# Forward pass of a hybrid attention, state-space and feed-forward block stack

A Trainium2 kernel in raw Bass, and a series of changes to it. Each change is traced through the code, then its result is given.

The kernel keeps the activations X on chip and runs two mixer1 layers, then an even and an odd mixer, with six feed-forward blocks placed as plan_chunks lists them. SP streams weight chunks into the two slots of wa and wb, TensorE forms the products in the eight PSUM banks of PS, ScalarE evaluates activation functions such as Square, Ln, Exp and Silu, and VectorE does most of the remaining arithmetic. W0, W1, W2, QK, G and MIX are fixed buffers that successive steps reuse. Semaphores supply the ordering between engines: each compute engine keeps its own expected counts in upto, product waits for a chunk's prod_done count, and chain makes an engine wait for its own last instruction. norm_rope is shared by most steps and passes work around through nr_raw, nr_sq, nr_ms, nr_rs, nr_n, nr_rot and nr_done.

## The inputs

The reference program's inputs, by name, type and shape:

~~~text
x: float32 [1, 256, 1024]
positions: int32 [1, 256]
mix_norm_g: float32 [2, 1024]
w_in: float32 [2, 1024, 2660]
moba_qk_g: float32 [2, 2, 64]
mla_q_norm_g: float32 [2, 192]
mla_kv_norm_g: float32 [2, 128]
mla_w_uq: float32 [2, 192, 384]
mla_w_ukv: float32 [2, 128, 512]
mla_qk_g: float32 [2, 2, 96]
ssm_conv_w: float32 [2, 4, 512]
ssm_conv_b: float32 [2, 512]
ssm_dt_bias: float32 [2, 4]
ssm_a_log: float32 [2, 4]
ssm_d: float32 [2, 4]
ssm_norm_g: float32 [2, 256]
head_out_g: float32 [2, 3, 4, 64]
w_out: float32 [2, 1024, 1024]
ffn_norm_g: float32 [2, 1024]
ffn_w_in: float32 [2, 1024, 5632]
ffn_conv_w: float32 [2, 3, 5632]
ffn_conv_b: float32 [2, 5632]
ffn_w_out: float32 [2, 2816, 1024]
meta_tokens_2: float32 [16, 1024]
ffn1_norm_2: float32 [2, 1024]
ffn1_w_in_2: float32 [2, 1024, 5632]
ffn1_w_out_2: float32 [2, 2816, 1024]
mix_norm_2: float32 [2, 1024]
ffn2_norm_2: float32 [2, 1024]
ffn2_w_in_2: float32 [2, 1024, 5632]
ffn2_w_out_2: float32 [2, 2816, 1024]
ev_w_in_2: float32 [1, 1024, 5192]
ev_a_q_norm_2: float32 [1, 64]
ev_a_k_norm_2: float32 [1, 64]
ev_w_out_2: float32 [1, 1536, 1024]
od_w_in_2: float32 [1, 1024, 1280]
od_c_q_norm_2: float32 [1, 64]
od_c_k_norm_2: float32 [1, 64]
od_c_sinks_2: float32 [1, 8]
od_d_mix_2: float32 [1, 4, 128, 128]
od_d_scale_2: float32 [1, 512]
od_w_out_2: float32 [1, 1024, 1024]
~~~

## The kernel

This version passes the check below. Parts that the changes do not touch are left out, as marked.

~~~python
from collections import namedtuple
from contextlib import ExitStack
import numpy as np
import concourse.bass as bass
from concourse import mybir
F32 = mybir.dt.float32
I32 = mybir.dt.int32
ALU = mybir.AluOpType
ACT = mybir.ActivationFunctionType
AX = mybir.AxisListType
P = 128
D = 1024
KD = D // P
SEQ = 256
META = 16
TT = SEQ + META
DEPTH = 2
FF = 2816
KF = FF // P
FCH = 256
NFI = FF // FCH
OCH = 256
NFO = D // OCH
HD = 64
TOPK = min(256, SEQ // 4)
EPS = 1e-6
NEG = -1e30
TAKEN = -3e38
IN1 = 2660
TILES1 = [(0, 128), (128, 128)]
TILES2 = [(0, 80), (80, 128), (208, 64)]
NormPlan = namedtuple("NormPlan", "T n src ms dst gains rows width one over_tiles rot norm post")
SoftPlan = namedtuple("SoftPlan", "T tiles heads masks scale head0 sink copy_to")
SIGNALS = '''
    con_in par_in x_in pos_in mask_in swa_in wm_in0 wm_in1 out_written wa0 wa1 wb0 wb1
    dve_chain act_chain rope_ang rope_ready
    x_done squares sumsq rstd_ready h_ready
    prod_done silu_done act_done conv_init conv_done out_done
    nr_raw nr_sq nr_ms nr_rs nr_n nr_rot nr_done
    v_ready v_zero sub_done kr_ready qk_ready pv_done pv_copied
    sm_qk sm_nb sm_exp sm_p sm_pt sm_ptc
    sb_z sb_na sb_l sb_sp sb_tail sb_arg sb_e sb_a
    ssm_init ssm_conv ssm_xc ssm_na ssm_l ssm_dt ssm_tr ssm_cb ssm_arg ssm_e ssm_m ssm_y
    ix_logit ix_relu ix_acc ix_ready iw_ready picked_ready
    rt_s rt_m gate_ready dx_ready pool_y mix_ready'''
Signals = namedtuple("Signals", SIGNALS)
def plan_chunks():
    out, done = [], 0
    def add(source, width, steps):
        nonlocal done
        done += steps
        out.append((source, width, done))
    def ffn(f):
        for j in range(NFI):
            add(("ffn", f, j), KD * 2 * FCH, 2)
    mix = 0
    def mixer(widths):
        nonlocal mix
        for w in widths:
            add(("mix", mix), w, 1)
            mix += 1
    for l in range(DEPTH):
        mixer(MIX1)
        ffn(l)
    ffn(2)
    mixer(MIX_EVEN)
    ffn(3)
    ffn(4)
    mixer(MIX_ODD)
    ffn(5)
    return out
MIX1 = [KD * 512, KD * 512, KD * 420, KD * 512, KD * 512, KD * 256, KD * 512, KD * 512]
MIX_EVEN = [KD * 512] * 4 + [KD * 136] + [KD * 512] * 6 + [12 * 256] * 4
MIX_ODD = [KD * 512, KD * 384, KD * 512, 4 * 128, KD * 512, KD * 512]
WM = 2 * 384 + 4 * 96 + 256
# ... lines 76 to 82 left out
PC = columns([(f"{n}{l}", w) for l in range(DEPTH) for n, w in [
# ... lines 84 to 87 left out
CC = columns([("ident", 128), ("ones", 128), ("blk", 128), ("rot", 128), ("rot_mla", 128), ("later", 128),
# ... lines 89 to 93 left out
    def put(name, a):
        a = np.asarray(a, np.float32)
        c[:a.shape[0], CC[name]:CC[name] + a.shape[1]] = a
# ... lines 97 to 150 left out
def build_program(nc, wmix, wfi, wfo, wmla, params, consts, masks, xin, positions, out):
# ... lines 152 to 158 left out
    with ExitStack() as ctx:
        def sb(name, shape, dt=F32):
            return ctx.enter_context(nc.sbuf_tensor(name, shape, dt))
        PS = ctx.enter_context(nc.psum_tensor("PS", [P, 8, 512], F32))
# ... lines 163 to 165 left out
        X = sb("X", [P, KD, TT])
        H = sb("H", [P, KD, TT])
# ... lines 168 to 174 left out
        QK = sb("QK", [P, 8, TT])
        VP = sb("VP", [P, 3, 8, P])
        MIX = sb("MIX", [P, 12, TT])
        G = sb("G", [P, 8, TT])
# ... lines 179 to 181 left out
        PT = hidden[:, 0:12, :].rearrange("p (k h) t -> p k h t", k=3)
        PB = hidden[:, 12:16, :]
        IQ = hidden[:, 16:20, :]
        IK = hidden[:, 20, :]
        dts = hidden[0:4, 21, :]
        rawdt, dt_, acum = G[0:4, 0, :], G[0:4, 1, :], G[0:4, 2, :]
        ea = small[0:4, 0:1]
        ZS = G[:, 4:6, :]
        CQ, CKV, KR = G[:, 4:6, :], G[:, 6, :], G[:, 7, :]
        cols = small[:, 1:17]
        negmax = small[:, 17:21]
        rowsum = small[:, 21:25]
        sinkex = small[:, 25:29]
        iwc = small[:, 29:53]
        top8 = small[:, 53:61]
        S = Signals(*[ctx.enter_context(nc.semaphore(n)) for n in SIGNALS.split()])
        def C(name, width, rows=P):
            return con[0:rows, CC[name]:CC[name] + width]
        def A(name, i=0, rows=P):
            return par[0:rows, PC[name] + i:PC[name] + i + 1]
        ident, ones, blk = C("ident", P), C("ones", P), C("blk", P)
        def wat(slot, n, w):
            return wa[:, slot, 0:n * w].rearrange("p (k c) -> p k c", k=n)
        WA = (S.wa0, S.wa1)
        WB = (S.wb0, S.wb1)
        rope64 = (C("rot", P), rope[:, 0, :], rope[:, 1, :])
        rope_mla = (C("rot_mla", 96, 96), rope[0:96, 2, :], rope[0:96, 3, :])
        rope_ret = (C("rot", P), C("rcos", TT), C("rsin", TT))
        def norm_plan(T, n, src, ms, dst, gains=None, rows=P, width=P, one=None, over_tiles=False, rot=None,
                      norm=True, post=None):
            return NormPlan(T, n, src, ms, dst, gains, rows, width, ones if one is None else one, over_tiles, rot,
                            norm, post)
        def per_head(a, n):
            return a.unsqueeze(1).to_broadcast([a.shape[0], n, a.shape[1]])
        def moba_qk(l):
            return norm_plan(SEQ, 4, 0, 4, QK[:, 0:4, 0:SEQ], [A(f"mobaq{l}")] * 2 + [A(f"mobak{l}")] * 2,
                             width=HD, one=blk, rot=rope64)
        def head_norm(l, m):
            return norm_plan(SEQ, 2, 0, 4, MIX[:, 2 * m:2 * m + 2, 0:SEQ],
                             [A(f"headg{l}", 2 * m), A(f"headg{l}", 2 * m + 1)], width=HD, one=blk)
        def mla_cq(l):
            return norm_plan(SEQ, 2, 0, 4, CQ[0:96, :, 0:SEQ], [A(f"mlacq{l}", i, 96) for i in range(2)], rows=96,
                             width=192, over_tiles=True)
        def mla_ckv(l):
            return norm_plan(SEQ, 1, 2, 5, CKV[:, 0:SEQ].unsqueeze(1), [A(f"mlackv{l}")], width=128)
        def mla_qk(l, k):
            return norm_plan(SEQ, 4, 0, 4, QK[0:96, 4 * k:4 * k + 4, 0:SEQ], [A(f"mlak{l}" if k else f"mlaq{l}", 0, 96)] * 4,
                             rows=96, width=96, rot=rope_mla)
        def ssm_out(l):
            return norm_plan(SEQ, 2, W0[:, 0:2, 0:SEQ], 4, MIX[:, 6:8, 0:SEQ], [A(f"ssmg{l}", i) for i in range(2)],
                             width=256, over_tiles=True)
        def qk2(name, n, t0):
            return norm_plan(TT, n, 0, 4, QK[:, t0:t0 + n, :], [A(name)] * n, width=HD, one=blk)
        def ret_qk(k):
            return norm_plan(TT, 4, 0, 4, QK[:, 4 * k:4 * k + 4, :], rot=rope_ret, norm=False,
                             post=None if k else C("rq", 4 * TT).rearrange("p (m t) -> p m t", m=4))
        def ret_out(g):
            return norm_plan(TT, 4, 4, 0, MIX[:, 4 + 4 * g:8 + 4 * g, :], width=P, post=G[:, 4 * g:4 * g + 4, :])
        def soft_plan(T, tiles, heads, masks, scale, head0=0, sink=False, copy_to=None):
            return SoftPlan(T, tiles, heads, masks, scale, head0, sink, copy_to)
        def half(t, h):
            return QK[HD * (h % 2):HD * (h % 2) + HD, t, :]
        def soft1():
            return [C("softmask", 256)[:, P:2 * P], C("softmask", 256)]
        def moba_soft():
            return soft_plan(SEQ, TILES1, [(half(h // 2, h), half(2 + h // 2, h)) for h in range(4)], soft1(), HD ** -0.5)
        def mla_soft():
            return soft_plan(SEQ, TILES1, [(QK[0:96, h, :], QK[0:96, 4 + h, :]) for h in range(4)], soft1(), 96 ** -0.5)
        def dsa_soft(g):
            return soft_plan(TT, TILES2, [(half(h // 2, h), half(4 + h // 2, h)) for h in range(4 * g, 4 * g + 4)],
                             [picked[:, i, :] for i in range(3)], HD ** -0.5, 4 * g, copy_to=MIX[:, 2 * g:2 * g + 2, :])
        def swa_soft(g):
            return soft_plan(TT, TILES2, [(half(h // 2, h), half(4 + g, h)) for h in range(4 * g, 4 * g + 4)],
                             [mask[:, i, :] for i in range(3)], HD ** -0.5, 4 * g, sink=True,
                             copy_to=MIX[:, 2 * g:2 * g + 2, :])
        def counter():
            seen = {}
            def upto(s, n=1):
                seen[id(s)] = seen.get(id(s), 0) + n
                return seen[id(s)]
            return upto
        def chunk_counter():
            taken = [0]
            def take(n=1):
                taken[0] += n
                return taken[0] - n
# ... lines 268 to 270 left out
        def _(sp):
            sp.dma_start(X[:, :, META:TT], xin[:, 0:KD * SEQ].rearrange("p (k t) -> p k t", k=KD)).then_inc(S.x_in, 16)
            sp.dma_start(X[:, :, 0:META], xin[:, KD * SEQ:KD * TT].rearrange("p (k t) -> p k t", k=KD)).then_inc(S.x_in, 16)
            sp.dma_start(con[:], consts).then_inc(S.con_in, 16)
            sp.dma_start(par[:], params).then_inc(S.par_in, 16)
            sp.dma_start(posi[:], positions.to_broadcast([P, SEQ])).then_inc(S.pos_in, 16)
            sp.dma_start(mask[:].rearrange("p q t -> p (q t)"), masks[0]).then_inc(S.mask_in, 16)
            take = chunk_counter()
            take_b = chunk_counter()
            def slot_free(c):
                if c >= 2:
                    sp.wait_ge(S.prod_done, chunks[c - 2][2])
            def load_mix(n):
                for _ in range(n):
# ... lines 285 to 287 left out
                    src = wmix[mix_at[source[1]]:mix_at[source[1]] + P * width].rearrange("(p w) -> p w", p=P)
                    sp.dma_start(wa[:, c % 2, 0:width], src).then_inc(WA[c % 2], 16)
            def load_out(f, q):
                b = take_b()
                if b >= 2:
                    sp.wait_ge(S.out_done, 2 * (b - 1))
                sp.dma_start(wb[:, b % 2, :], wfo[f * NFO + q]).then_inc(WB[b % 2], 16)
            def load_ffn(f):
                load_out(f, 0)
                load_out(f, 1)
                c = take(NFI)
                done = chunks[c][2] - 2
                slot_free(c)
                with sp.Fori(0, NFI // 2) as i:
                    for s in range(2):
                        sp.wait_ge(S.prod_done, 4 * i + (done - 2 + 2 * s))
                        sp.dma_start(wa[:, (c + s) % 2, :], wfi[bass.ds(i * 2 + (f * NFI + s), 1)].rearrange(
                            "o p w -> (o p) w")).then_inc(WA[(c + s) % 2], 16)
                slot_free(c + NFI - 1)
                sp.dma_start(wa[:, (c + NFI - 1) % 2, :], wfi[f * NFI + NFI - 1]).then_inc(WA[(c + NFI - 1) % 2], 16)
                load_out(f, 2)
                load_out(f, 3)
            def load_mla(l, c_free):
                if l:
                    sp.wait_ge(S.prod_done, c_free)
                sp.dma_start(wm[:], wmla[l]).then_inc((S.wm_in0, S.wm_in1)[l], 16)
            load_mix(2)
            load_mla(0, 0)
# ... lines 316 to 322 left out
            load_ffn(3)
            sp.wait_ge(S.picked_ready, 3)
            sp.dma_start(mask[:].rearrange("p q t -> p (q t)"), masks[1]).then_inc(S.swa_in, 16)
            load_ffn(4)
            load_mix(len(MIX_ODD))
            load_ffn(5)
            sp.wait_ge(S.x_done, 1 + 2 * DEPTH + 3 * DEPTH)
            sp.dma_start(out, X[:, :, META:TT]).then_inc(S.out_written, 16)
            sp.wait_ge(S.out_written, 16)
        @block.tensor
        def _(pe):
# ... lines 334 to 338 left out
            def input_norm(T):
                pe.wait_ge(S.squares, upto(S.squares))
                for k in range(KD):
                    mm = pe.matmul(PS[:, 7, 0:T], ones, H[:, k, 0:T], start=k == 0, stop=k == KD - 1)
                mm.then_inc(S.sumsq, 1)
                pe.wait_ge(S.h_ready, upto(S.h_ready))
            def tiles(w, cuts, T, src=None, kt=KD, rows=P):
                src = H if src is None else src
# ... lines 347 to 358 left out
            def norm_rope(q):
                if q.norm:
                    pe.wait_ge(S.nr_sq, upto(S.nr_sq))
                    for i in range(q.n):
                        bank, first, last = (q.ms, i == 0, i == q.n - 1) if q.over_tiles else (q.ms + i, True, True)
                        mm = pe.matmul(PS[0:q.rows, bank, 0:q.T], q.one[0:q.rows, 0:q.rows], W1[0:q.rows, i, 0:q.T],
                                       start=first, stop=last)
                    mm.then_inc(S.nr_ms, 1)
                if q.rot:
                    pe.wait_ge(S.nr_n, upto(S.nr_n))
                    for i in range(q.n):
                        mm = pe.matmul(PS[0:q.rows, i, 0:q.T], q.rot[0], W2[0:q.rows, i, 0:q.T], start=True, stop=True)
                    mm.then_inc(S.nr_rot, 1)
                pe.wait_ge(S.nr_done, upto(S.nr_done))
# ... lines 373 to 380 left out
            def softmax(a):
                for qt, (q0, ql) in enumerate(a.tiles):
                    keys = q0 + ql
                    for h, (q, k) in enumerate(a.heads):
                        mm = pe.matmul(PS[0:ql, h, 0:keys], q[:, q0:q0 + ql], k[:, 0:keys], start=True, stop=True)
                    mm.then_inc(S.sm_qk, 1)
                    pe.wait_ge(S.sm_p, upto(S.sm_p))
                    if qt:
                        pe.wait_ge(S.sm_ptc, upto(S.sm_ptc))
                    for kt in range(qt + 1):
                        t0, tl = a.tiles[kt]
                        for h in range(4):
                            mm = pe.transpose(PS[0:tl, 4 + kt, h * P:h * P + ql], PB[0:ql, h, t0:t0 + tl],
                                              ident[0:ql, 0:ql])
                    mm.then_inc(S.sm_pt, 1)
                pe.wait_ge(S.sm_ptc, upto(S.sm_ptc))
                values(a.T, a.tiles, a.head0)
                if a.copy_to is not None:
                    pe.wait_ge(S.pv_copied, upto(S.pv_copied))
            def mixer1(l):
# ... lines 401 to 435 left out
                for kt in (1, 0):
                    R = SEQ - P * kt
# ... lines 438 to 549 left out
            def odd():
                input_norm(TT)
                c = take()
                tiles(wat(landed(c), KD, 512), [(P * i, P, i) for i in range(4)], TT).then_inc(S.prod_done, 1)
                norm_rope(qk2("odq", 4, 0))
                c = take()
                w = wat(landed(c), KD, 384)
                tiles(w, [(0, P, 0), (P, P, 1)], TT)
                tokens(w, 256, P, TILES2, [(7, 0), (7, P), (7, 2 * P)]).then_inc(S.prod_done, 1)
                norm_rope(qk2("odk", 2, 4))
                c = take()
                tiles(wat(landed(c), KD, 512), [(P * i, P, i) for i in range(4)], TT).then_inc(S.prod_done, 1)
                pe.wait_ge(S.v_ready, upto(S.v_ready))
                pe.wait_ge(S.dx_ready, upto(S.dx_ready))
                softmax(swa_soft(0))
                softmax(swa_soft(1))
                c = take()
                w = wat(landed(c), 4, P)
                pe.wait_ge(S.pool_y, upto(S.pool_y))
                for g in range(4):
                    mm = pe.matmul(PS[:, g, 0:TT], w[:, g, :], W2[:, g, :], start=True, stop=True)
                mm.then_inc(S.prod_done, 1)
                pe.wait_ge(S.mix_ready, upto(S.mix_ready))
                for j in range(2):
                    c = take()
                    tiles(wat(landed(c), KD, 512), [(P * i, P, 4 * j + i) for i in range(4)], TT, src=MIX
                          ).then_inc(S.prod_done, 1)
# ... lines 577 to 618 left out
        def _(act):
            upto, take = counter(), chunk_counter()
            acts = [4]
            def chain(ins):
                ins.then_inc(S.act_chain, 1)
                act.wait_ge(S.act_chain, upto(S.act_chain))
            def product(c):
                act.wait_ge(S.prod_done, chunks[c][2])
            def input_norm(T, t0):
                act.wait_ge(S.x_done, upto(S.x_done))
                act.activation(H[:, :, 0:T], X[:, :, t0:t0 + T], ACT.Square).then_inc(S.squares, 1)
                act.wait_ge(S.sumsq, upto(S.sumsq))
                chain(act.activation(rstd[:, 0:T], PS[:, 7, 0:T], ACT.Ln, bias=C("eps", 1), scale=1.0 / D))
                act.activation(rstd[:, 0:T], rstd[:, 0:T], ACT.Exp, scale=-0.5).then_inc(S.rstd_ready, 1)
            def norm_rope(q):
                if not q.norm:
                    return
                src = q.src
                if isinstance(q.src, int):
                    act.wait_ge(S.nr_raw, upto(S.nr_raw))
                    src = W0[0:q.rows, 0:q.n, 0:q.T]
                act.activation(W1[0:q.rows, 0:q.n, 0:q.T], src, ACT.Square).then_inc(S.nr_sq, 1)
                act.wait_ge(S.nr_ms, upto(S.nr_ms))
                m = 1 if q.over_tiles else q.n
                w = W1[0:q.rows, 0:m, 0:q.T]
                chain(act.activation(w, PS[0:q.rows, q.ms:q.ms + m, 0:q.T], ACT.Ln, bias=C("eps", 1, q.rows),
                                     scale=1.0 / q.width))
                act.activation(w, w, ACT.Exp, scale=-0.5).then_inc(S.nr_rs, 1)
            def softmax(a):
                for qt, (q0, ql) in enumerate(a.tiles):
                    keys = q0 + ql
                    act.wait_ge(S.sm_nb, upto(S.sm_nb))
                    for h in range(4):
                        ex = act.activation(PB[0:ql, h, 0:keys], PB[0:ql, h, 0:keys], ACT.Exp, bias=negmax[0:ql, h:h + 1],
                                            scale=a.scale, accum_out=rowsum[0:ql, h:h + 1])
                    if a.sink:
                        act.activation(sinkex[0:ql, :], sinkex[0:ql, :], ACT.Exp).then_inc(S.sm_exp, 1)
                    else:
                        ex.then_inc(S.sm_exp, 1)
                    act.wait_ge(S.sm_pt, upto(S.sm_pt))
                    for kt in range(qt + 1):
                        t0, tl = a.tiles[kt]
                        cp = act.copy(PT[0:tl, kt, :, q0:q0 + ql],
                                      PS[0:tl, 4 + kt, :].rearrange("p (h q) -> p h q", h=4)[:, :, 0:ql])
                    cp.then_inc(S.sm_ptc, 1)
            def mixer1(l):
                input_norm(SEQ, META)
                take()
                norm_rope(moba_qk(l))
                take()
                softmax(moba_soft())
                norm_rope(head_norm(l, 0))
                product(take())
                act.copy(KR[0:96, 0:SEQ], PS[0:96, 3, 0:SEQ])
                act.copy(rawdt[:, 0:SEQ], PS[0:4, 7, 0:SEQ]).then_inc(S.kr_ready, 1)
                norm_rope(mla_cq(l))
                norm_rope(mla_ckv(l))
                norm_rope(mla_qk(l, 0))
                norm_rope(mla_qk(l, 1))
                softmax(mla_soft())
                norm_rope(head_norm(l, 1))
                product(take())
                act.copy(QK[:, 0:4, 0:SEQ], PS[:, 0:4, 0:SEQ]).then_inc(S.qk_ready, 1)
                for kt in (1, 0):
                    R = SEQ - P * kt
                    w = W1[:, :, 0:R]
                    act.wait_ge(S.sb_na, upto(S.sb_na))
                    chain(act.activation(w, w, ACT.Exp))
                    act.activation(w, w, ACT.Ln, bias=1.0).then_inc(S.sb_l, 1)
                    act.wait_ge(S.sb_arg, upto(S.sb_arg))
                    act.activation(w, W0[:, :, 0:R], ACT.Exp).then_inc(S.sb_e, 1)
                norm_rope(head_norm(l, 2))
                product(take())
                product(take())
                act.activation(ZS[:, :, 0:SEQ], PS[:, 4:6, 0:SEQ], ACT.Silu)
                for n in range(4):
                    ins = act.activation(W0[:, n, 0:SEQ], PS[:, n, 0:SEQ], ACT.Identity, bias=A(f"ssmb{l}", n),
                                         scale=A(f"ssmw{l}", 4 * n + 3))
                ins.then_inc(S.ssm_init, 1)
                act.wait_ge(S.ssm_conv, upto(S.ssm_conv))
                act.activation(QK[:, 0:4, 0:SEQ], W0[:, :, 0:SEQ], ACT.Silu).then_inc(S.ssm_xc, 1)
                act.wait_ge(S.ssm_na, upto(S.ssm_na))
                chain(act.activation(dts[:, 0:SEQ], dts[:, 0:SEQ], ACT.Exp))
                act.activation(dts[:, 0:SEQ], dts[:, 0:SEQ], ACT.Ln, bias=1.0)
                act.activation(ea, A(f"alog{l}", 0, 4), ACT.Exp).then_inc(S.ssm_l, 1)
                for kt in range(2):
                    R = SEQ - P * kt
                    act.wait_ge(S.ssm_arg, upto(S.ssm_arg))
                    act.activation(W1[:, :, 0:R], W0[:, :, 0:R], ACT.Exp).then_inc(S.ssm_e, 1)
                act.wait_ge(S.ssm_y, upto(S.ssm_y))
                norm_rope(ssm_out(l))
                take(2)
            def even():
                input_norm(TT, 0)
                take()
                norm_rope(qk2("evq", 4, 0))
                take()
                norm_rope(qk2("evk", 4, 4))
                take()
                product(take())
                act.copy(IQ[:, :, :], PS[:, 0:4, 0:TT])
                product(take())
                act.copy(IK, PS[:, 4, 0:TT]).then_inc(S.ix_ready, 1)
                for qt, (q0, ql) in enumerate(TILES2):
                    for g in range(2):
                        act.wait_ge(S.ix_logit, upto(S.ix_logit))
                        if qt or g:
                            act.wait_ge(S.ix_acc, upto(S.ix_acc))
                        act.activation(W0[0:ql, :, 0:q0 + ql], PS[0:ql, 0:4, 0:q0 + ql], ACT.Relu).then_inc(S.ix_relu, 1)
                upto(S.ix_acc)
                softmax(dsa_soft(0))
                softmax(dsa_soft(1))
                take(2)
                take(2)
                for g in range(2):
                    product(take())
                    act.activation(G[:, 4 * g:4 * g + 4, :], PS[:, 4 * g:4 * g + 4, 0:TT], ACT.Silu).then_inc(S.gate_ready, 1)
                for g in range(2):
                    norm_rope(ret_out(g))
                take(4)
            def odd():
                input_norm(TT, 0)
                take()
                norm_rope(qk2("odq", 4, 0))
                take()
                norm_rope(qk2("odk", 2, 4))
                product(take())
                act.copy(IQ[:, :, :], PS[:, 0:4, 0:TT]).then_inc(S.dx_ready, 1)
                softmax(swa_soft(0))
                softmax(swa_soft(1))
                take(3)
            def ffn(T, t0, conv=None):
                input_norm(T, t0)
                c = take(NFI)
                done = chunks[c][2] - 2
                def pair(i, r):
                    act.wait_ge(S.prod_done, i + (done + r + 1))
                    act.wait_ge(S.act_done, i + (acts[0] + r - 1))
                    if conv is None:
                        act.activation(W0[:, r % 2, 0:T], PS[:, 2 * r, 0:T], ACT.Silu).then_inc(S.silu_done, 1)
                        return
                    for j in range(2):
                        at = PC[conv] + 4 * j
                        tap = par[:, bass.ds(i * 8 + (8 * r + at + 2), 1)]
                        bias = par[:, bass.ds(i * 8 + (8 * r + at + 3), 1)]
                        ins = act.activation(W1[:, 2 * (r % 2) + j, 0:T], PS[:, 2 * r + j, 0:T], ACT.Identity, bias=bias,
                                             scale=tap)
                    ins.then_inc(S.conv_init, 1)
                    act.wait_ge(S.conv_done, i + (convs[0] + r + 1))
                    act.activation(W0[:, r % 2, 0:T], W1[:, 2 * (r % 2), 0:T], ACT.Silu).then_inc(S.silu_done, 1)
                with act.Fori(0, NFI // 2) as i:
                    for r in range(4):
                        pair(4 * i, r)
                for r in range(2):
                    pair(KF - 2, r)
                acts[0] += KF
                if conv is not None:
                    convs[0] += KF
            convs = [0]
            act.wait_ge(S.par_in, 16)
            act.wait_ge(S.con_in, 16)
            act.wait_ge(S.rope_ang, 1)
            for j in range(2):
                act.activation(rope[:, 2 * j + 1, :], W1[:, j, 0:SEQ], ACT.Sin)
                ins = act.activation(rope[:, 2 * j, :], W2[:, j, 0:SEQ], ACT.Sin, bias=C("halfpi", 1), scale=-1.0)
            ins.then_inc(S.rope_ready, 1)
            upto(S.rope_ang)
            for l in range(DEPTH):
# ... lines 787 to 795 left out
        def _(dve):
            upto, take = counter(), chunk_counter()
            acts, convs, silus = [4], [0], [0]
            def chain(ins):
                ins.then_inc(S.dve_chain, 1)
                dve.wait_ge(S.dve_chain, upto(S.dve_chain))
            def product(c):
                dve.wait_ge(S.prod_done, chunks[c][2])
            def input_norm(T, t0, gain):
                dve.wait_ge(S.rstd_ready, upto(S.rstd_ready))
                for k in range(KD):
                    ins = dve.scalar_tensor_tensor(out=H[:, k, 0:T], in0=X[:, k, t0:t0 + T], scalar=A(gain, k),
                                                   in1=rstd[:, 0:T], op0=ALU.mult, op1=ALU.mult)
                ins.then_inc(S.h_ready, 1)
            def norm_rope(q):
                w0, w1, w2 = (w[0:q.rows, 0:q.n, 0:q.T] for w in (W0, W1, W2))
                tail = q.rot or q.post is not None
                if q.norm:
                    if isinstance(q.src, int):
                        dve.tensor_copy(w0, PS[0:q.rows, q.src:q.src + q.n, 0:q.T]).then_inc(S.nr_raw, 1)
                    dve.wait_ge(S.nr_rs, upto(S.nr_rs))
                    for i in range(q.n):
                        rs = W1[0:q.rows, 0 if q.over_tiles else i, 0:q.T]
                        o = (W2[0:q.rows, i, 0:q.T] if tail else q.dst[:, i, :])
                        if q.gains:
                            ins = dve.scalar_tensor_tensor(out=o, in0=W0[0:q.rows, i, 0:q.T], scalar=q.gains[i], in1=rs,
                                                           op0=ALU.mult, op1=ALU.mult)
                        else:
                            ins = dve.tensor_tensor(out=o, in0=W0[0:q.rows, i, 0:q.T], in1=rs, op=ALU.mult)
                else:
                    ins = dve.tensor_copy(w2, PS[0:q.rows, q.src:q.src + q.n, 0:q.T])
                if not tail:
                    ins.then_inc(S.nr_done, 1)
                    dve.wait_ge(S.nr_done, upto(S.nr_done))
                    return
                if q.rot:
                    ins.then_inc(S.nr_n, 1)
                    _, cos, sin = q.rot
                    dve.wait_ge(S.nr_rot, upto(S.nr_rot))
                    dve.tensor_tensor(out=w0, in0=w2, in1=per_head(cos, q.n), op=ALU.mult)
                    chain(dve.tensor_tensor(out=w1, in0=PS[0:q.rows, 0:q.n, 0:q.T], in1=per_head(sin, q.n), op=ALU.mult))
                    if q.post is None:
                        dve.tensor_tensor(out=q.dst, in0=w0, in1=w1, op=ALU.add).then_inc(S.nr_done, 1)
                        dve.wait_ge(S.nr_done, upto(S.nr_done))
                        return
                    chain(dve.tensor_tensor(out=w2, in0=w0, in1=w1, op=ALU.add))
                else:
                    chain(ins)
                dve.tensor_tensor(out=q.dst, in0=w2, in1=q.post, op=ALU.mult).then_inc(S.nr_done, 1)
                dve.wait_ge(S.nr_done, upto(S.nr_done))
            def softmax(a):
                for qt, (q0, ql) in enumerate(a.tiles):
                    keys = q0 + ql
                    pb = PB[0:ql, :, 0:keys]
                    dve.wait_ge(S.sm_qk, upto(S.sm_qk))
                    if qt:
                        dve.wait_ge(S.sm_pt, upto(S.sm_pt))
                    chain(dve.tensor_tensor(out=pb, in0=PS[0:ql, 0:4, 0:keys], in1=per_head(a.masks[qt][0:ql, 0:keys], 4),
                                            op=ALU.add))
                    chain(dve.tensor_reduce(out=negmax[0:ql, :], in_=pb, axis=AX.X, op=ALU.max))
                    if a.sink:
                        sk = par[0:ql, PC["sink"] + a.head0:PC["sink"] + a.head0 + 4]
                        chain(dve.tensor_scalar(negmax[0:ql, :], negmax[0:ql, :], a.scale, None, ALU.mult))
                        chain(dve.tensor_tensor(out=negmax[0:ql, :], in0=negmax[0:ql, :], in1=sk, op=ALU.max))
                        chain(dve.tensor_scalar(negmax[0:ql, :], negmax[0:ql, :], -1.0, None, ALU.mult))
                        dve.tensor_tensor(out=sinkex[0:ql, :], in0=negmax[0:ql, :], in1=sk, op=ALU.add).then_inc(S.sm_nb, 1)
                    else:
                        dve.tensor_scalar(negmax[0:ql, :], negmax[0:ql, :], -a.scale, None, ALU.mult).then_inc(S.sm_nb, 1)
                    dve.wait_ge(S.sm_exp, upto(S.sm_exp))
                    if a.sink:
                        chain(dve.tensor_tensor(out=rowsum[0:ql, :], in0=rowsum[0:ql, :], in1=sinkex[0:ql, :], op=ALU.add))
                    chain(dve.reciprocal(rowsum[0:ql, :], rowsum[0:ql, :]))
                    dve.tensor_tensor(out=pb, in0=pb, in1=rowsum[0:ql, :].unsqueeze(2).to_broadcast([ql, 4, keys]),
                                      op=ALU.mult).then_inc(S.sm_p, 1)
                upto(S.sm_pt)
                if a.copy_to is not None:
                    dve.wait_ge(S.pv_done, upto(S.pv_done))
                    dve.tensor_copy(a.copy_to, PS[:, 0:2, 0:a.T]).then_inc(S.pv_copied, 1)
            def copy_heads(rows, kt, head0, n, src):
                s = src.rearrange("p (h d) -> p h d", h=n)
                dve.tensor_copy(VP[0:rows, kt, head0:head0 + n:2, 0:HD], s[:, 0:n:2, :])
                return dve.tensor_copy(VP[0:rows, kt, head0 + 1:head0 + n:2, HD:P], s[:, 1:n:2, :])
            def mixer1(l):
# ... lines 879 to 882 left out
                for kt in range(2):
                    ins = copy_heads(P, kt, 0, 8, PS[:, 4 + kt, :])
                ins.then_inc(S.v_ready, 1)
                softmax(moba_soft())
                dve.wait_ge(S.pv_done, upto(S.pv_done))
                norm_rope(head_norm(l, 0))
                product(take())
                norm_rope(mla_cq(l))
                norm_rope(mla_ckv(l))
                dve.wait_ge(S.sub_done, upto(S.sub_done))
                norm_rope(mla_qk(l, 0))
                dve.wait_ge(S.sub_done, upto(S.sub_done))
                norm_rope(mla_qk(l, 1))
                dve.wait_ge(S.sub_done, upto(S.sub_done))
                for kt in range(2):
                    ins = copy_heads(P, kt, 0, 4, PS[:, 4 + kt, 0:256])
                ins.then_inc(S.v_ready, 1)
                softmax(mla_soft())
                dve.wait_ge(S.pv_done, upto(S.pv_done))
                norm_rope(head_norm(l, 1))
                take()
                for kt in (1, 0):
                    R = SEQ - P * kt
                    w0, w1 = W0[:, :, 0:R], W1[:, :, 0:R]
                    sp_ = (W2 if kt == 0 else QK[:, 4:8, :])[:, :, 0:R]
                    strict = per_head(C("strict", SEQ)[:, 0:R], 4)
                    dve.wait_ge(S.sb_z, upto(S.sb_z))
                    chain(dve.tensor_scalar(w0, PS[:, 0:4, 0:R], HD ** -0.5, None, ALU.mult))
                    dve.scalar_tensor_tensor(out=w1, in0=w0, scalar=-1.0, in1=w0, op0=ALU.mult,
                                             op1=ALU.min).then_inc(S.sb_na, 1)
                    dve.wait_ge(S.sb_l, upto(S.sb_l))
                    chain(dve.scalar_tensor_tensor(out=sp_, in0=w0, scalar=0.0, in1=w1, op0=ALU.max, op1=ALU.add))
                    dve.tensor_tensor(out=sp_, in0=sp_, in1=strict, op=ALU.mult).then_inc(S.sb_sp, 1)
                    chain(dve.scalar_tensor_tensor(out=w0, in0=w0, scalar=0.0, in1=w1, op0=ALU.min, op1=ALU.subtract))
                    dve.wait_ge(S.sb_tail, upto(S.sb_tail))
                    for j in range(2):
                        ins = dve.tensor_tensor(out=W0[:, 2 * j:2 * j + 2, 0:R], in0=W0[:, 2 * j:2 * j + 2, 0:R],
                                                in1=PS[:, 4 + j, 0:2 * R].rearrange("p (h t) -> p h t", h=2),
                                                op=ALU.subtract)
                    ins.then_inc(S.sb_arg, 1)
                    dve.wait_ge(S.sb_e, upto(S.sb_e))
                    dve.tensor_tensor(out=PT[:, kt, :, P * kt:SEQ], in0=w1, in1=strict, op=ALU.mult).then_inc(S.sb_a, 1)
                    dve.wait_ge(S.sb_a, upto(S.sb_a))
                dve.wait_ge(S.pv_done, upto(S.pv_done))
                norm_rope(head_norm(l, 2))
                take(2)
                chain(dve.tensor_scalar(rawdt[:, 0:SEQ], rawdt[:, 0:SEQ], A(f"dtb{l}", 0, 4), None, ALU.add))
                dve.scalar_tensor_tensor(out=dts[:, 0:SEQ], in0=rawdt[:, 0:SEQ], scalar=-1.0, in1=rawdt[:, 0:SEQ],
                                         op0=ALU.mult, op1=ALU.min).then_inc(S.ssm_na, 1)
                dve.wait_ge(S.ssm_init, upto(S.ssm_init))
                for s in range(1, 4):
                    for n in range(4):
# ... lines 935 to 937 left out
                    if s < 3:
                        chain(ins)
                ins.then_inc(S.ssm_conv, 1)
                dve.wait_ge(S.ssm_l, upto(S.ssm_l))
                chain(dve.scalar_tensor_tensor(out=dt_[:, 0:SEQ], in0=rawdt[:, 0:SEQ], scalar=0.0, in1=dts[:, 0:SEQ],
                                               op0=ALU.max, op1=ALU.add))
                chain(dve.tensor_scalar(dts[:, 0:SEQ], dt_[:, 0:SEQ], ea, -1.0, ALU.mult, ALU.mult))
                dve.tensor_tensor_scan(acum[:, 0:SEQ], C("ones", P, 4)[:, 0:1].to_broadcast([4, SEQ]), dts[:, 0:SEQ], 0.0,
                                       ALU.mult, ALU.add).then_inc(S.ssm_dt, 1)
                dve.wait_ge(S.ssm_tr, upto(S.ssm_tr))
                chain(dve.tensor_copy(cols, PS[:, 7, 0:16]))
                for kt in range(2):
                    copy_heads(P, kt, 0, 4, PS[:, 6, 256 * kt:256 * kt + 256])
                dve.wait_ge(S.ssm_cb, upto(S.ssm_cb))
                for kt in range(2):
                    R = SEQ - P * kt
                    for h in range(4):
                        ins = dve.scalar_tensor_tensor(out=W0[:, h, 0:R], in0=PS[:, h, P * kt:SEQ],
                                                       scalar=cols[:, 8 + 4 * kt + h:9 + 4 * kt + h],
                                                       in1=C("ssmmask", SEQ)[:, 0:R], op0=ALU.subtract, op1=ALU.min)
                    ins.then_inc(S.ssm_arg, 1)
                    dve.wait_ge(S.ssm_e, upto(S.ssm_e))
                    for h in range(4):
                        ins = dve.scalar_tensor_tensor(out=PT[:, kt, h, P * kt:SEQ],
                                                       in0=PS[:, 4 + h // 2, 256 * kt:256 * kt + R],
                                                       scalar=cols[:, 4 * kt + h:4 * kt + h + 1], in1=W1[:, h, 0:R],
                                                       op0=ALU.mult, op1=ALU.mult)
                    ins.then_inc(S.ssm_m, 1)
                dve.wait_ge(S.pv_done, upto(S.pv_done))
                for n in range(2):
                    ins = dve.scalar_tensor_tensor(out=W0[:, n, 0:SEQ], in0=QK[:, n, 0:SEQ], scalar=A(f"dskip{l}", n),
# ... lines 969 to 1047 left out
            def odd():
                dve.memset(VP[:], 0.0).then_inc(S.v_zero, 1)
                dve.wait_ge(S.v_zero, upto(S.v_zero))
                input_norm(TT, 0, "mix2g1")
                product(take())
                norm_rope(qk2("odq", 4, 0))
                product(take())
                for kt, (t0, tl) in enumerate(TILES2):
                    for g in range(2):
                        src = PS[0:tl, 7, P * kt + HD * g:P * kt + HD * g + HD].unsqueeze(1).to_broadcast([tl, 2, HD])
                        dve.tensor_copy(VP[0:tl, kt, 4 * g:4 * g + 4:2, 0:HD], src)
                        dve.tensor_copy(VP[0:tl, kt, 4 * g + 1:4 * g + 4:2, HD:P], src)
                norm_rope(qk2("odk", 2, 4))
                take()
                dve.memset(small[:, 0:1], 0.0).then_inc(S.v_ready, 1)
                dve.wait_ge(S.dx_ready, upto(S.dx_ready))
                dve.wait_ge(S.swa_in, 16)
                src, bufs = IQ, [W0, W1, W0, W1]
                for lv, w in enumerate(bufs):
                    s = 1 << lv
                    dve.tensor_copy(w[:, lv:4, 0:s], src[:, lv:4, 0:s])
                    chain(dve.tensor_tensor(out=w[:, lv:4, s:TT], in0=src[:, lv:4, s:TT], in1=src[:, lv:4, 0:TT - s],
                                            op=ALU.add))
                    fix = C("cfix", 64)[:, 16 * lv:16 * lv + 16]
                    dve.tensor_copy(W2[:, lv, 16:TT], w[:, lv, 16:TT])
                    chain(dve.tensor_tensor(out=W2[:, lv, 0:16], in0=w[:, lv, 0:16], in1=fix, op=ALU.mult))
                    ins = dve.scalar_tensor_tensor(out=W2[:, lv, :], in0=W2[:, lv, :], scalar=1.0 / (2 << lv),
                                                   in1=IQ[:, lv, :], op0=ALU.mult, op1=ALU.subtract)
                    src = w
                ins.then_inc(S.pool_y, 1)
                softmax(swa_soft(0))
                softmax(swa_soft(1))
                product(take())
                for g in range(4):
                    ins = dve.tensor_scalar(MIX[:, 4 + g, :], PS[:, g, 0:TT], A("dscale", g), None, ALU.mult)
                ins.then_inc(S.mix_ready, 1)
                for j in range(2):
                    product(take())
                    xs = X[:, 4 * j:4 * j + 4, :]
                    ins = dve.tensor_tensor(out=xs, in0=xs, in1=PS[:, 4 * j:4 * j + 4, 0:TT], op=ALU.add)
                ins.then_inc(S.x_done, 1)
# ... lines 1089 to 1165 left out
    def add(w, rows=P):
        mix.append(tile_rows(w, rows).ravel())
# ... lines 1168 to 1208 left out
def layout_params(i):
    par = np.zeros((P, PC["end"]), np.float32)
    def put(name, a, at=0):
        a = np.asarray(a)
        par[:a.shape[1], PC[name] + at:PC[name] + at + a.shape[0]] = a.T
    for l in range(DEPTH):
        put(f"mixg{l}", i["mix_norm_g"][l].reshape(8, P))
        put(f"ffng{l}", i["ffn_norm_g"][l].reshape(8, P))
        put(f"mobaq{l}", np.tile(i["moba_qk_g"][l, 0], 2)[None])
        put(f"mobak{l}", np.tile(i["moba_qk_g"][l, 1], 2)[None])
# ... lines 1219 to 1234 left out
    for name, key in (("evq", "ev_a_q_norm_2"), ("evk", "ev_a_k_norm_2"), ("odq", "od_c_q_norm_2"), ("odk", "od_c_k_norm_2")):
        put(name, np.tile(i[key][0], 2)[None])
# ... lines 1237 to 1239 left out
def kernel(**inputs):
# ... lines 1241 to 1244 left out
    def features(x):
        return x.T.reshape(KD, P, x.shape[0]).transpose(1, 0, 2).reshape(P, -1)
# ... lines 1247 to 1253 left out
    args = [nc.dram_tensor(n, a.shape, mybir.dt.from_np(a.dtype), kind="ExternalInput").ap() for n, a in arrays.items()]
    out = nc.dram_tensor("out_y", (P, KD, SEQ), F32, kind="ExternalOutput").ap()
# ... lines 1256 to 1260 left out
~~~

## The check

Each version is built for the chip and then run in the instruction-level simulator with its race detector on. The run must end, and the outputs must be finite and agree with the reference within bounds. A version can fail by a data race (a PSUM bank conflict among them), a semaphore race, a deadlock, NaN or inf, wrong values, a read of memory that it has not written, or a refusal by the build. The simulator fills memory that was never written with NaN and refuses most reads of bytes that still belong to an earlier tile.

## Change 1, to the kernel above

~~~diff
--- before.py
+++ after.py
@@ -1,5 +1,5 @@
-from collections import namedtuple
 from contextlib import ExitStack
+from types import SimpleNamespace
 import numpy as np
 import concourse.bass as bass
 from concourse import mybir
@@ -29,21 +29,7 @@
 IN1 = 2660
 TILES1 = [(0, 128), (128, 128)]
 TILES2 = [(0, 80), (80, 128), (208, 64)]
-NormPlan = namedtuple("NormPlan", "T n src ms dst gains rows width one over_tiles rot norm post")
-SoftPlan = namedtuple("SoftPlan", "T tiles heads masks scale head0 sink copy_to")
-SIGNALS = '''
-    con_in par_in x_in pos_in mask_in swa_in wm_in0 wm_in1 out_written wa0 wa1 wb0 wb1
-    dve_chain act_chain rope_ang rope_ready
-    x_done squares sumsq rstd_ready h_ready
-    prod_done silu_done act_done conv_init conv_done out_done
-    nr_raw nr_sq nr_ms nr_rs nr_n nr_rot nr_done
-    v_ready v_zero sub_done kr_ready qk_ready pv_done pv_copied
-    sm_qk sm_nb sm_exp sm_p sm_pt sm_ptc
-    sb_z sb_na sb_l sb_sp sb_tail sb_arg sb_e sb_a
-    ssm_init ssm_conv ssm_xc ssm_na ssm_l ssm_dt ssm_tr ssm_cb ssm_arg ssm_e ssm_m ssm_y
-    ix_logit ix_relu ix_acc ix_ready iw_ready picked_ready
-    rt_s rt_m gate_ready dx_ready pool_y mix_ready'''
-Signals = namedtuple("Signals", SIGNALS)
+CHUNKS = []
 def plan_chunks():
     out, done = [], 0
     def add(source, width, steps):
@@ -194,7 +180,20 @@
         sinkex = small[:, 25:29]
         iwc = small[:, 29:53]
         top8 = small[:, 53:61]
-        S = Signals(*[ctx.enter_context(nc.semaphore(n)) for n in SIGNALS.split()])
+        S = SimpleNamespace(**{n: ctx.enter_context(nc.semaphore(n)) for n in [
+            "con_in", "par_in", "x_in", "pos_in", "mask_in", "swa_in", "wm_in0", "wm_in1", "out_written",
+            "wa0", "wa1", "wb0", "wb1",
+            "dve_chain", "act_chain", "rope_ang", "rope_ready",
+            "x_done", "squares", "sumsq", "rstd_ready", "h_ready",
+            "prod_done", "silu_done", "act_done", "conv_init", "conv_done", "out_done",
+            "nr_raw", "nr_sq", "nr_ms", "nr_rs", "nr_n", "nr_rot", "nr_done",
+            "v_ready", "v_zero", "sub_done", "kr_ready", "qk_ready", "pv_done", "pv_copied",
+            "sm_qk", "sm_nb", "sm_exp", "sm_p", "sm_pt", "sm_ptc", "sink_in", "sink_out",
+            "sb_z", "sb_na", "sb_l", "sb_sp", "sb_tail", "sb_arg", "sb_e", "sb_a",
+            "z_silu", "ssm_init", "ssm_conv", "ssm_xc", "ssm_na", "ssm_l", "ssm_dt", "ssm_tr", "ssm_cb", "ssm_arg",
+            "ssm_e", "ssm_m", "ssm_y",
+            "ix_logit", "ix_relu", "ix_acc", "ix_ready", "iw_ready", "picked_ready",
+            "rt_s", "rt_m", "gate_ready", "dx_ready", "pool_y", "mix_ready"]})
         def C(name, width, rows=P):
             return con[0:rows, CC[name]:CC[name] + width]
         def A(name, i=0, rows=P):
@@ -209,8 +208,9 @@
         rope_ret = (C("rot", P), C("rcos", TT), C("rsin", TT))
         def norm_plan(T, n, src, ms, dst, gains=None, rows=P, width=P, one=None, over_tiles=False, rot=None,
                       norm=True, post=None):
-            return NormPlan(T, n, src, ms, dst, gains, rows, width, ones if one is None else one, over_tiles, rot,
-                            norm, post)
+            return SimpleNamespace(T=T, n=n, src=src, ms=ms, dst=dst, gains=gains, rows=rows, width=width,
+                                   one=ones if one is None else one, over_tiles=over_tiles, rot=rot, norm=norm,
+                                   post=post)
         def per_head(a, n):
             return a.unsqueeze(1).to_broadcast([a.shape[0], n, a.shape[1]])
         def moba_qk(l):
@@ -238,7 +238,8 @@
         def ret_out(g):
             return norm_plan(TT, 4, 4, 0, MIX[:, 4 + 4 * g:8 + 4 * g, :], width=P, post=G[:, 4 * g:4 * g + 4, :])
         def soft_plan(T, tiles, heads, masks, scale, head0=0, sink=False, copy_to=None):
-            return SoftPlan(T, tiles, heads, masks, scale, head0, sink, copy_to)
+            return SimpleNamespace(T=T, tiles=tiles, heads=heads, masks=masks, scale=scale, head0=head0, sink=sink,
+                                   copy_to=copy_to)
         def half(t, h):
             return QK[HD * (h % 2):HD * (h % 2) + HD, t, :]
         def soft1():
@@ -922,7 +923,6 @@
                     ins.then_inc(S.sb_arg, 1)
                     dve.wait_ge(S.sb_e, upto(S.sb_e))
                     dve.tensor_tensor(out=PT[:, kt, :, P * kt:SEQ], in0=w1, in1=strict, op=ALU.mult).then_inc(S.sb_a, 1)
-                    dve.wait_ge(S.sb_a, upto(S.sb_a))
                 dve.wait_ge(S.pv_done, upto(S.pv_done))
                 norm_rope(head_norm(l, 2))
                 take(2)
~~~

The change replaces the namedtuples with SimpleNamespace objects, adds a CHUNKS list and the semaphores sink_in, sink_out and z_silu, and drops VectorE's wait on sb_a in mixer1. Two things are to be checked: whether every use of S and of the plan objects works with the new type and semaphore list, and whether the next pass's write of W1 follows the PT product's read of it.

The printed code reaches semaphores and plans by attribute: `S.prod_done`, `q.rot`, `a.sink`. The new list holds 83 names, the 80 of SIGNALS plus sink_in, sink_out and z_silu, within the 256 on the core, of which some are reserved.

In pass kt = 1 the PT product reads W1[:, :, 0:128]; pass kt = 0 writes W1[:, :, 0:256] through `out=w1`. Between them stands `chain(dve.tensor_scalar(w0, ...))`, a later VectorE instruction whose completion is awaited. VectorE's queue is strict FIFO, so that wait also covers the product queued ahead of it; the Trainium skill's VectorE page finds one intervening op, or a semaphore, enough to clear even a same-engine read-after-write, and both are present. The tensor_scalar writes W0, which the product does not touch, and ScalarE's read of W0 is behind sb_e. After the last pass, ScalarE's Square into W1 waits for nr_raw, raised by a VectorE copy queued behind the product.

Verdict: it passes the check.

Result: the version passed the check.

## Change 2, on top of change 1

~~~diff
--- before.py
+++ after.py
@@ -298,10 +298,12 @@
                 load_out(f, 1)
                 c = take(NFI)
                 done = chunks[c][2] - 2
-                slot_free(c)
                 with sp.Fori(0, NFI // 2) as i:
                     for s in range(2):
-                        sp.wait_ge(S.prod_done, 4 * i + (done - 2 + 2 * s))
+                        if s == 0:
+                            sp.wait_ge(S.prod_done, 4 * i + (done - 2))
+                        else:
+                            sp.wait_ge(S.prod_done, 4 * i + done)
                         sp.dma_start(wa[:, (c + s) % 2, :], wfi[bass.ds(i * 2 + (f * NFI + s), 1)].rearrange(
                             "o p w -> (o p) w")).then_inc(WA[(c + s) % 2], 16)
                 slot_free(c + NFI - 1)
@@ -923,6 +925,7 @@
                     ins.then_inc(S.sb_arg, 1)
                     dve.wait_ge(S.sb_e, upto(S.sb_e))
                     dve.tensor_tensor(out=PT[:, kt, :, P * kt:SEQ], in0=w1, in1=strict, op=ALU.mult).then_inc(S.sb_a, 1)
+                    dve.wait_ge(S.sb_a, upto(S.sb_a))
                 dve.wait_ge(S.pv_done, upto(S.pv_done))
                 norm_rope(head_norm(l, 2))
                 take(2)
~~~

The change removes slot_free(c) ahead of the Fori in load_ffn, writes the loop's prod_done wait as two branches, and puts back VectorE's wait on sb_a in mixer1. Two things are to be checked: whether the first wait in that loop covers the last read of wa slot c % 2 by chunk c - 2, and whether the sb_a wait asks for the count its own pass reaches.

MIX1 has eight one-step chunks, so chunks[0][2] to chunks[7][2] are 1 to 8. ffn(0) starts at c = 8 with chunks[8][2] = 10 and done = 8. Slot 0 of wa receives chunks 0, 2, 4 and 6, which raise wa0 to 16, 32, 48 and 64, and then chunk 8. At i = 0, s = 0 the loop waits for `4 * i + (done - 2)`, which is 6. Chunk 6 finishes at chunks[6][2] = 7, the count slot_free(c) asked for; done - 2 matches chunk c - 2 only where chunk c - 1 has two steps, and chunk 7 has one.

Count 6 vouches for chunk 5's product and for chunk 4's weights, wa0 at 48. Nothing shows that chunk 6's load has landed or been read, yet the new load writes the same 4096 columns. The Trainium skill's DMA page says that two DMAs on one queue are not ordered in their writes, so the two writes of wa race.

The sb_a place is in order: one increment and one upto per pass give 1 and 2, then 3 and 4.

Verdict: it fails with a data race.

Result: the version failed with a data race.

~~~text
RaceCondition: Single-core race (core 0)
WRITE(wa) without proper synchronization with prior op WRITE(wa) that updates wa0 to 64, but this WRITE only waited on wa0 >= 48. Both are SDMA packets (numbered per (queue, engine) ring, over the whole run, in the order their producers registered them): prior is packets on HWDGE queue of SP (qSPDynamicHW) engines 0,1,2,3,4,5,6,7,8,9,10,11,12,13,14,15 (#13 on engine 0); current is packets on HWDGE queue of SP (qSPDynamicHW) engines 0,1,2,3,4,5,6,7,8,9,10,11,12,13,14,15 (#17 on engine 0): same ring (engine 0), but no packet from #13 up to (not including) #17 carries DMB or WB, and a bit on the  [cut]
[cut]
~~~

## Change 3, to the kernel above

~~~diff
--- before.py
+++ after.py
@@ -667,17 +667,24 @@
                 norm_rope(moba_qk(l))
                 take()
                 softmax(moba_soft())
+                act.wait_ge(S.pv_done, upto(S.pv_done))
                 norm_rope(head_norm(l, 0))
                 product(take())
                 act.copy(KR[0:96, 0:SEQ], PS[0:96, 3, 0:SEQ])
                 act.copy(rawdt[:, 0:SEQ], PS[0:4, 7, 0:SEQ]).then_inc(S.kr_ready, 1)
                 norm_rope(mla_cq(l))
+                act.wait_ge(S.nr_done, upto(S.nr_done, 3) )
                 norm_rope(mla_ckv(l))
+                act.wait_ge(S.sub_done, upto(S.sub_done))
                 norm_rope(mla_qk(l, 0))
+                act.wait_ge(S.sub_done, upto(S.sub_done))
                 norm_rope(mla_qk(l, 1))
+                upto(S.sub_done)
                 softmax(mla_soft())
+                act.wait_ge(S.pv_done, upto(S.pv_done))
                 norm_rope(head_norm(l, 1))
                 product(take())
+                act.wait_ge(S.nr_done, upto(S.nr_done, 4))
                 act.copy(QK[:, 0:4, 0:SEQ], PS[:, 0:4, 0:SEQ]).then_inc(S.qk_ready, 1)
                 for kt in (1, 0):
                     R = SEQ - P * kt
~~~

The change adds ScalarE waits on pv_done, nr_done and sub_done between the steps of mixer1, up to the copy into QK. Two things are to be checked: whether each awaited count is reached without work that ScalarE issues only after the wait, and whether ScalarE's accesses to W0, W1 and QK stay ordered in both layers under the counts that its upto keeps.

In layer 0 ScalarE asks for pv_done 1 and 2. VectorE awaits the same counts at the same points, before the copies that raise nr_raw for head_norm(l, 0) and head_norm(l, 1), which ScalarE needs next. sub_done 1 and 2 likewise stand on VectorE before mla_qk(l, 0) and mla_qk(l, 1); the bare upto makes 3, VectorE's third. nr_done 3 closes moba_qk, head_norm and mla_cq, and 7 adds mla_ckv, both mla_qk and the second head_norm. ScalarE has already issued each of those plans' nr_rs, so no wait needs its later work.

Each mixer1 holds four VectorE waits on pv_done and nine ScalarE norm_rope calls, so layer 1 starts from 4 and 9 while ScalarE's counters stand at 2 and 7. It then asks for pv_done 3 and 4 and nr_done 10 and 14, where those steps reach 5, 6, 12 and 16. Lower counts are met sooner. The order does not rest on them: Square into W1 still follows nr_raw, raised behind VectorE's own full nr_done count, and the copy into QK still follows `product(take())`.

Verdict: it passes the check.

Result: the version passed the check.

## Change 4, to the kernel above

~~~diff
--- before.py
+++ after.py
@@ -733,14 +733,20 @@
                 for g in range(2):
                     product(take())
                     act.activation(G[:, 4 * g:4 * g + 4, :], PS[:, 4 * g:4 * g + 4, 0:TT], ACT.Silu).then_inc(S.gate_ready, 1)
+                upto(S.pv_done, 2)
                 for g in range(2):
+                    act.wait_ge(S.pv_done, upto(S.pv_done))
+                    if g:
+                        act.wait_ge(S.nr_done, upto(S.nr_done))
                     norm_rope(ret_out(g))
+                upto(S.nr_done)
                 take(4)
             def odd():
                 input_norm(TT, 0)
-                take()
+                product(take())
                 norm_rope(qk2("odq", 4, 0))
-                take()
+                product(take())
+                act.wait_ge(S.nr_done, upto(S.nr_done))
                 norm_rope(qk2("odk", 2, 4))
                 product(take())
                 act.copy(IQ[:, :, :], PS[:, 0:4, 0:TT]).then_inc(S.dx_ready, 1)
~~~

The change adds ScalarE waits on pv_done and nr_done around ret_out in even, and turns two take() calls in odd into product waits with an nr_done wait after the second. Two things are to be checked: whether every pv_done and nr_done count awaited is reached before ScalarE must proceed, and whether TensorE can finish each chunk named by product(take()) in odd while ScalarE waits.

ScalarE's counter for pv_done becomes 2 at `upto(S.pv_done, 2)`, so the loop asks for 3 and 4. VectorE's mixer1 awaits pv_done four times per call, and plan_chunks puts both mixer1 layers before MIX_EVEN, so eight increments precede even. nr_done is asked for as 1 at g = 1, advanced to 2 after the loop, and asked for as 3 in odd. Layer 0 alone has nine norm_rope calls on ScalarE, each closed by VectorE's nr_done. Every count was reached long before ScalarE arrives.

In odd, the first `product(take())` follows input_norm, where ScalarE has issued squares and rstd_ready; VectorE's h_ready and TensorE's tiles then raise prod_done. Before the second, ScalarE has issued nr_sq and nr_rs for odq. The odq plan has no rot, so VectorE raises nr_done without further ScalarE work, after which TensorE leaves norm_rope and runs tiles and tokens for that chunk. The takes still sum to 1 + 1 + 1 + 3 = 6, the length of MIX_ODD, and no existing wait is lost.

Verdict: it passes the check.

Result: the version passed the check.

## Change 5, on top of change 4

~~~diff
--- before.py
+++ after.py
@@ -710,15 +710,17 @@
                 take(2)
             def even():
                 input_norm(TT, 0)
-                take()
+                product(take())
                 norm_rope(qk2("evq", 4, 0))
-                take()
+                product(take())
+                act.wait_ge(S.nr_done, upto(S.nr_done))
                 norm_rope(qk2("evk", 4, 4))
                 take()
                 product(take())
                 act.copy(IQ[:, :, :], PS[:, 0:4, 0:TT])
                 product(take())
                 act.copy(IK, PS[:, 4, 0:TT]).then_inc(S.ix_ready, 1)
+                upto(S.nr_done)
                 for qt, (q0, ql) in enumerate(TILES2):
                     for g in range(2):
                         act.wait_ge(S.ix_logit, upto(S.ix_logit))
@@ -730,23 +732,18 @@
                 softmax(dsa_soft(1))
                 take(2)
                 take(2)
+                upto(S.nr_done, 2)
                 for g in range(2):
                     product(take())
                     act.activation(G[:, 4 * g:4 * g + 4, :], PS[:, 4 * g:4 * g + 4, 0:TT], ACT.Silu).then_inc(S.gate_ready, 1)
-                upto(S.pv_done, 2)
                 for g in range(2):
-                    act.wait_ge(S.pv_done, upto(S.pv_done))
-                    if g:
-                        act.wait_ge(S.nr_done, upto(S.nr_done))
                     norm_rope(ret_out(g))
-                upto(S.nr_done)
                 take(4)
             def odd():
                 input_norm(TT, 0)
-                product(take())
+                take()
                 norm_rope(qk2("odq", 4, 0))
-                product(take())
-                act.wait_ge(S.nr_done, upto(S.nr_done))
+                take()
                 norm_rope(qk2("odk", 2, 4))
                 product(take())
                 act.copy(IQ[:, :, :], PS[:, 0:4, 0:TT]).then_inc(S.dx_ready, 1)
~~~

The change moves ScalarE's product waits and nr_done wait from odd to the start of even, and removes the pv_done and nr_done waits around ret_out. Two things are to be checked: whether the prod_done and nr_done counts awaited in even are reached without later ScalarE work, and whether ScalarE's accesses to W0 and W1 in norm_rope(ret_out(g)) are ordered by the remaining semaphores.

The first two chunks of MIX_EVEN are KD * 512 wide, four 128-column tiles each, and the evq and evk plans have n = 4 and src = 0. VectorE's copy of those four banks raises nr_raw, which ScalarE awaits at the head of norm_rope in either version. In the version it starts from, ScalarE issued nothing between rstd_ready and that wait, nor between evq's nr_rs and evk's nr_raw, so the products which those copies read arise without it. The nr_done wait asks for 1, met by layer 0's first norm_rope; the bare uptos reach 2 and then 4 with no wait.

The removed waits around ret_out asked for pv_done 3 and 4 and nr_done 1, all reached in layer 0, so they ordered nothing there. ret_out has src = 4, so ScalarE waits for nr_raw before Square reads W0 and writes W1, and for nr_ms before Ln overwrites W1. VectorE's copy for g = 1 stands behind its nr_done wait closing g = 0. In odd, VectorE's own `product(take())` precedes each copy that raises nr_raw.

Verdict: it passes the check.

Result: the version passed the check.
